# A change to a kernel

A Trainium2 kernel in Tile. Each change is traced through the code before it is run; then its result is given, and at the end why.

## The inputs

From the reference program:

~~~python
D_MODEL = 1024
BATCH = 1
SEQ = 256
DEPTH = 2
N_META = 16
BLOCK = 128
META_PAD = BLOCK - N_META
HEAD_DIM = 64
ROPE_THETA = 10000.0
NORM_EPS = 1e-6
NEG_INF = -1e30
SWA_HEADS = D_MODEL // (2 * HEAD_DIM)
SWA_KV_HEADS = SWA_HEADS // 4
SWA_GROUP = SWA_HEADS // SWA_KV_HEADS
SWA_WINDOW = 128
SWA_WIDTH = SWA_HEADS * HEAD_DIM
SWA_KV_WIDTH = SWA_KV_HEADS * HEAD_DIM
CONV_CHANNELS = D_MODEL // 2
CONV_WIDTH = 31
CONV_LN_EPS = 1e-5
SB_HEADS = D_MODEL // HEAD_DIM
SB_WIDTH = SB_HEADS * HEAD_DIM
AB_SPLITS = (SWA_WIDTH, SWA_KV_WIDTH, SWA_KV_WIDTH, SWA_WIDTH, 2 * CONV_CHANNELS, CONV_CHANNELS)
AB_IN = sum(AB_SPLITS)
AB_MIX = SWA_WIDTH + CONV_CHANNELS
SB_SPLITS = (SB_WIDTH, SB_WIDTH, SB_WIDTH, SB_WIDTH)
SB_IN = sum(SB_SPLITS)
N_EVEN = (DEPTH + 1) // 2
N_ODD = DEPTH // 2
N_EVEN_2 = (DEPTH + 1) // 2
N_ODD_2 = DEPTH // 2
EPS = 1e-6
GM_GROUPS = 4
GM_CH = D_MODEL // 8
GM_WIDTH = GM_GROUPS * GM_CH
GM_CHUNK = 128
POOL_WINDOWS = (2, 4, 8, 16)
def setup_inputs(seed=0):
    out = dict(first_inputs(seed))
    for name, value in second_inputs(seed + 1).items():
        if name != "x":
            out[name + "_2"] = value
    return out
def setup_inputs(seed=0):
    import zlib
    import numpy as np
    out = dict(_drawn_inputs(seed))
    spreads = {}
    factors = {'ab_sinks': 7.86,
     'ab_conv_ln_b': 3.14,
     'ada_b_2': 3.335,
     'norm_mix_2': 8.0,
     'norm_ffn_2': 43.177,
     'ev_g_v_2': 42.52,
     'ev_b_s_2': 30.042,
     'ev_pool_scale_2': 21.957,
     'od_lam_q1_2': 64.0,
     'od_lam_k1_2': 64.0,
     'od_lam_q2_2': 200.0,
     'od_lam_k2_2': 8.0,
     'od_g_sub_2': 200.0,
     'final_norm_2': 22.788}
    for name, (base, spread) in spreads.items():
        noise = np.random.default_rng([zlib.crc32(name.encode()), seed]).standard_normal(out[name].shape)
        drawn = base * np.exp(spread * noise) if base else spread * noise
        out[name] = __import__('jax').numpy.asarray(drawn.astype(out[name].dtype))
    for name, factor in factors.items():
        out[name] = (out[name] * factor).astype(out[name].dtype)
    return out
~~~

## The kernel

This version passes the check below. Parts that the changes do not touch are left out, as marked.

~~~python
from contextlib import ExitStack
import math
import numpy as np
import concourse.bass as bass
import concourse.tile as tile
from concourse import _compat, mybir
from concourse._compat import with_exitstack
from concourse.act_sets import SETS as _ACT_SETS
def _quiet(*args, **kwargs):
    pass
for _mod in (_compat, bass):
    for _name in ("log", "logger"):
# ... lines 13 to 28 left out
D = 1024
NX = 256
NM = 16
T1 = NX + NM
KC = D // P
NEG = -1.0e30
def _consts():
# ... lines 36 to 62 left out
    mm = np.full((P, NM), NEG, f)
    mm[:NM] = swa[:NM, :NM]
    c["mM"] = mm
# ... lines 66 to 70 left out
    xq = np.arange(NX) + NM
    kc = r + NM + P
    mc = np.where((r[:, None] >= 112) & (kc[:, None] < xq[None, -16:]), 0.0, NEG)
    c["sb"] = np.concatenate([np.where(r[:, None] < xq[None, :], 0.0, NEG),
                              np.where(r[:, None] + P < xq[None, 112:], 0.0, NEG), mc, mc], axis=1)
    c["causal"] = np.where(r[None, :] <= r[:, None], 0.0, NEG)
    c["tril_sT"] = (r[:, None] <= r[None, :]).astype(f)
    t = np.arange(NX)
    c["icnt"] = np.broadcast_to(
        np.stack([1.0 / np.minimum(t[:16] + 1, w) for w in (2, 4, 8, 16)])[None], (P, 4, 16))
    out, off = [], {}
    n = 0
    for name, a in c.items():
        a = np.ascontiguousarray(a, dtype=f).reshape(P, -1)
        off[name] = (n, a.shape[1])
        n += a.shape[1]
# ... lines 87 to 92 stand in the diff
        self.tc = tc
        self.nc = tc.nc
        self.a = aps
        self.const_d = const
        self.bgs = []
        self.pend = []
        self.follow = []
        self.hooks = []
        self.steps = []
        self.bg1 = []
        self.ns1 = 0.0
        self.debt = [0.0, 0.0]
        self.n_uid = 0
        self.cur_set = None
        self.pool_share = 0.5
        self.psum = ctx.enter_context(tc.tile_pool(name="psum", bufs=1, space=PSUM))
# ... lines 109 to 113 left out
    SETS = {"Exp": "natural_log_exp_and_others", "Ln": "natural_log_exp_and_others",
            "Sigmoid": "sigmoid_and_others", "Silu": "silu_and_others", "Sin": "silu_and_others",
            "Gelu": "gelu_and_others", "Sqrt": "sqrt_and_others"}
    def table(self, func):
        name = self.SETS[func]
        if self.cur_set != name:
            self.cur_set = name
            i = [n.name for n in _ACT_SETS].index(name)
            self.nc.scalar.add_instruction(mybir.InstLoadActFuncSet(
                name=self.nc.get_next_instruction_name(), act_func_set_id=i, ins=[], outs=[]))
    def act(self, out, in_, func, **kw):
        if func in self.SETS:
            self.table(func)
        self.nc.scalar.activation(out=out, in_=in_, func=getattr(ACTF, func), **kw)
    def mark(self, name):
        _MARKS.append((name, int(self.nc.get_next_instruction_name().split("-")[1])))
    BANKS = {"aux": 2, "s": 2, "mm": 4}
# ... lines 131 to 135 left out
    def tick(self, ns):
        for i, (lane, n) in enumerate(((self.bgs, ns), (self.bg1, self.ns1))):
# ... lines 138 to 215 left out
    def w_spec(self, w, cols, kc=KC):
        out = []
        for m0 in cols:
            def dma(raw, m0=m0):
                self.nc.sync.dma_start(
                    raw[:, :kc * 256].rearrange("p (k m) -> p k m", k=kc),
                    w[:, m0:m0 + 256].rearrange("(k p) m -> p k m", p=P))
            out.append(("w", dma, kc // 4))
        return out
    def o_spec(self, w, order=range(KC)):
        out = []
        order = list(order)
        for m0 in range(0, w.shape[1], 512):
            for i in range(0, len(order), 4):
# ... lines 230 to 235 left out
                out.append(("w", dma, 2))
        return out
    def u_spec(self, u):
        out = []
        for r0 in range(0, u.shape[0], 256):
# ... lines 241 to 245 left out
            out.append(("u", dma, 2))
        return out
    def v_spec(self, v):
        out = []
        for r0 in range(0, v.shape[0], 256):
# ... lines 251 to 254 left out
            out.append(("v", dma, 2))
        return out
    def after_unit(self, ns):
        for todo in (self.follow, self.pend):
            if todo is self.follow:
                self.follow = later = []
            else:
                self.pend = []
            for f in todo:
                g = f()
                if g is not None:
                    later.append(g)
        if self.hooks:
            self.hooks.pop(0)()
        if self.steps:
            try:
                next(self.steps[0])
            except StopIteration:
                self.steps.pop(0)
        self.tick(ns)
# ... lines 275 to 281 stand in the diff
            ps = [self.bank(tags[e % len(tags)]) for _ in range(2)]
            nu = kc // 4
            for j in range(nu):
                hi, lo = self.take()
                pw = ((hi, hhi), (lo, hhi), (hi, hlo))
                if e == 0:
                    order = [(pas, mm, kk) for kk in range(4) for pas in range(3) for mm in range(2)]
                else:
                    order = [(pas, mm, kk) for pas in range(3) for mm in range(2) for kk in range(4)]
                n_of = [0, 0]
                for pas, mm, kk in order:
                    w, x = pw[pas]
                    o = kk * 256 + mm * P
                    n_of[mm] += 1
                    nc.tensor.matmul(ps[mm][:, :T], w[:, o:o + P], x[:, j * 4 + kk, :T],
                                     start=(j == 0 and n_of[mm] == 1),
# ... lines 298 to 304 stand in the diff
        order = list(order)
        for e in range(n):
            ps = [self.bank("mm") for _ in range(4)]
            nu = len(order) // 2
            for j in range(nu):
                if e == 0 and need is not None:
                    need(j)
                hi, lo = self.take()
                for mm in range(4):
                    for pas, (w, x) in enumerate(((hi, hhi), (hi, hlo), (lo, hhi))):
                        for kk in range(2):
                            o = kk * 512 + mm * P
                            nc.tensor.matmul(ps[mm][:, :T], w[:, o:o + P], x[:, order[j * 2 + kk], :T],
                                             start=(j == 0 and pas == 0 and kk == 0),
                                             stop=(j == nu - 1 and pas == 2 and kk == 1))
                    if j == nu - 1:
                        g = consume(4 * e + mm, ps[mm][:, :T])
                        if g is not None:
                            self.follow.append(g)
                self.after_unit(ns)
# ... lines 325 to 328 left out
    def rsqrt(self, r, ss, n, eps, pool, tag):
        nc = self.nc
        w = r.shape[-1]
        self.act(r, ss, "Ln", scale=1.0 / n, bias=self.eps[:r.shape[0], eps:eps + 1])
# ... lines 333 to 363 left out
    def pre_norm(self, l, i):
        g = self.per.tile([P, KC], F32, name=self.uid("gain"))
# ... lines 366 to 368 left out
        s = mod[:, :8].unsqueeze(2).to_broadcast([P, KC, 2])
# ... lines 370 to 376 left out
    def scale(self, x, gain):
# ... lines 378 to 382 left out
        def f(c):
            self.act(self.h[0][:, c, :n], x[:, c, :], "Identity", scale=gain[:, c:c + 1])
            if c:
                low(c - 1)
            if c == KC - 1:
                low(c)
        return f
    def stats(self, x, T, pool, r):
        nc = self.nc
        sq = [pool.tile([P, 4, T], F32, name=self.uid("sq"), tag=f"sq{i}", bufs=1) for i in range(2)]
        def squares():
            self.act(sq[0], x[:, :4, :], "Square")
            self.act(sq[1], x[:, 4:, :], "Square")
        def tree():
            nc.vector.tensor_add(sq[0], sq[0], sq[1])
            nc.vector.tensor_add(sq[0][:, :2, :], sq[0][:, :2, :], sq[0][:, 2:, :])
            nc.vector.tensor_add(sq[0][:, 0, :], sq[0][:, 0, :], sq[0][:, 1, :])
        def total():
# ... lines 401 to 407 stand in the diff
        sc = self.scratch
        xin = sc[:, 256:2304].rearrange("p (t d) -> p t d", t=2)
        mt = sc[:NM, 2304:3328]
        vr0, vr, ar, self.cwr = sc[:8, 3328:3456], sc[:85, :P], sc[:104, P:2 * P], sc[:124, 3456:3584]
        rows = [("ab_pre_norm", a["ab_pre_norm"][0], 8), ("ab_post_norm", a["ab_post_norm"][0], 8),
                ("sb_pre_norm", a["sb_pre_norm"][0], 8), ("sb_post_norm", a["sb_post_norm"][0], 8),
                ("norm_mix0", a["norm_mix_2"][0], 8), ("norm_mix1", a["norm_mix_2"][1], 8),
                ("norm_ffn0", a["norm_ffn_2"][0], 8), ("norm_ffn1", a["norm_ffn_2"][1], 8),
                ("final_norm", a["final_norm_2"], 8),
                ("conv_b", a["ab_conv_b"][0], 4), ("conv_ln_g", a["ab_conv_ln_g"][0], 4),
                ("conv_ln_b", a["ab_conv_ln_b"][0], 4), ("ev_g_v", a["ev_g_v_2"][0], 4),
                ("pool_scale", a["ev_pool_scale_2"][0], 4), ("g_sub", a["od_g_sub_2"][0], 1)]
        self.vec = per.tile([P, 93], F32, name="vec")
        self.adab = per.tile([P, 104], F32, name="adab")
        self.cact = per.tile([P, KC], F32, name="cact")
        self.mod = [per.tile([P, 48], F32, name=f"mod{l}") for l in range(2)]
        self.h = [per.tile([P, KC, T1], F32R, name=f"h{i}") for i in range(2)]
# ... lines 425 to 446 left out
        ps = self.bank("aux")
# ... lines 448 to 450 left out
        for c in range(KC):
            ps = self.bank("mm")
# ... lines 453 to 464 left out
        def vectors():
# ... lines 466 to 471 left out
            self.follow.append(out)
        self.vectors = vectors
    def ada(self, l, half, raw_at, acc_at, row, nbuf):
# ... lines 475 to 485 left out
        def total(p):
# ... lines 487 to 494 left out
        for n in range(12):
# ... lines 496 to 498 left out
            for k in range(4):
# ... lines 500 to 508 left out
                if k == 2 and k4 == 0 and p:
                    total(p - 1)
                yield 660.0
        yield 1320.0
        total(5)
# ... lines 514 to 517 left out
        ps = self.aux_ps()
# ... lines 519 to 539 left out
    def ab_specs(self):
# ... lines 541 to 543 left out
        return (self.w_spec(a["ab_w_in"][0], cols) + out[:1] + self.w_spec(a["ab_w_pw2"][0], [0, 256], kc=4) + out[1:])
    def post_in(self, y, acc, gain, T, pool):
        nc = self.nc
        last = {}
        def consume(m, ps):
            self.act(y[:, m, :], ps, "Identity", scale=gain[:, m:m + 1])
            sq = acc
            if m:
                sq = pool.tile([P, T], F32, name=self.uid("psq"), tag="psq", bufs=2)
            self.act(sq, ps, "Square")
            if m:
                if m > 1:
                    nc.vector.tensor_add(acc, acc, last[m - 1])
                last[m] = sq
            if m == KC - 1:
                nc.vector.tensor_add(acc, acc, sq)
        return consume
    def post_r(self, acc, T, pool):
        ps = self.bank("aux")
# ... lines 563 to 566 left out
    def ab_layer(self, pool):
        nc, a, T = self.nc, self.a, T1
# ... lines 569 to 584 left out
        ch = pool.tile([P, KC, T], F32R, name="cat_hi")
        cl = pool.tile([P, KC, T], F32R, name="cat_lo")
# ... lines 587 to 591 left out
        def conv_w():
# ... lines 593 to 598 left out
            self.follow.append(out)
        self.hooks += self.stats(self.xT, T, pool, r) + [conv_w]
# ... lines 601 to 632 left out
        def rope(ps, dst, last=None):
# ... lines 634 to 668 left out
        def consume(m, ps):
            if m < 4 or 10 <= m < 14:
                half, c = divmod(m % 10, 4)
                half, c, isa = m // 10, 2 * (m // 10) + m % 2, (m % 10) // 2
                if not isa:
                    nc.vector.tensor_mul(sg[:, c, :], ps, r)
                    self.act(sg[:, c, :], sg[:, c, :], "Sigmoid")
                    nc.gpsimd.tensor_mul(sg[:, c, :], sg[:, c, :], r)
                else:
                    nc.vector.tensor_mul(up[:, c, 30:], ps, sg[:, c, :])
                    if c == 3:
                        h = (K3 + 32) // 2
                        self.bg1.append(conv_pool(3, K3, (cv[:, 3, :], part[:, 1, :])))
                        self.bgs.append(taps((3, K3, h, part[:, 2, :]), (3, h, 31, part[:, 3, :])))
                    elif c == 2:
                        self.bgs.append(taps((2, 0, 16, cv[:, 2, :]), (2, 16, 31, part[:, 0, :])))
                    elif c == 1:
                        self.bgs.append(taps((0, 0, 31, cv[:, 0, :]), (1, 0, 31, cv[:, 1, :])))
                return
            if m == 4:
                return rope(ps, kr, keys)
            if m == 5:
                return vals(ps)
            if m < 10:
                if m == 9:
                    self.pool_share = 1.0
                return rope(ps, qr[:, m - 6, :], (lambda: self.steps.append(att())) if m == 9 else None)
            nc.vector.tensor_mul((ga if m < 18 else gb)[:, (m - 14) % 4, :], ps, r)
        qts = [(0, NM, NM, mM), (NM, P, NM + P, mA), (NM + P, P, T, mB)]
        kts = [(0, NM), (NM, P), (NM + P, P)]
        def att():
# ... lines 700 to 709 left out
            def scores(qi, hs):
                q0, nq, nk, mask = qts[qi]
                out = []
                for par in range(2):
# ... lines 714 to 719 left out
                    out.append((ps, mine))
# ... lines 721 to 795 left out
            late = []
            for step in plan:
                todo, late = late, []
                for f in todo:
                    f()
                for f, *args in step:
                    g = f(*args)
                    if g is not None:
                        late.append(g)
                yield
        def layer_norm(rest):
            sq = pool.tile([P, 4, T], F32, name="lnsq", tag="sq0")
            rl = pool.tile([P, T], F32, name="lnr")
            def total(x):
# ... lines 810 to 813 left out
            def mean():
# ... lines 815 to 818 left out
                ps = total(cv)
# ... lines 820 to 823 left out
            def var():
                ps = total(sq)
# ... lines 826 to 832 left out
                    self.split(zh[:, c, :], zl[:, c, :], z)
                self.act(gb, gb, "Silu")
            return [mean, var]
        def c_out(m, ps):
            t = pool.tile([P, T], F32, name=self.uid("co"), tag="ao", bufs=2)
            nc.vector.tensor_mul(t, ps, gb[:, m, :])
            self.split(ch[:, 4 + m, :], cl[:, 4 + m, :], t)
        def need(j):
            if j == 0:
                while self.steps or self.follow or self.pend:
                    self.after_unit(800.0)
                self.drain()
                self.hooks += layer_norm(None)
            if j == 2:
                self.flush()
                self.mark('ab_pw2')
# ... lines 849 to 855 stand in the diff
        sq = pool.tile([P, T], F32, name="absq", tag="vT")
        self.linear_o(2, (ch, cl), T, self.post_in(y, sq, self.v["ab_post_norm"], T, pool), need=need)
        self.mark('ab_post')
        r2 = self.post_r(sq, T, pool)
        nxt = self.scale(self.xT, self.v["sb_pre_norm"])
        for c in range(KC):
            t = pool.tile([P, T], F32, name=self.uid("pt"), tag="hn", bufs=3)
            nc.vector.tensor_mul(t, y[:, c, :], r2)
            nc.gpsimd.tensor_add(self.xT[:, c, :], self.xT[:, c, :], t)
            nxt(c)
    def sb_specs(self):
        a = self.a
        cols = ([2048 + 256 * e for e in range(4)] + [c for e in range(4) for c in (256 * e, 1024 + 256 * e)]
                + [3072 + 256 * e for e in range(4)])
        return self.w_spec(a["sb_w_in"][0], cols) + self.o_spec(a["sb_w_out"][0])
    def sb_layer(self, pool):
        nc, a, T = self.nc, self.a, T1
# ... lines 873 to 875 left out
        q = tl([P, KC, NX], "sbq")
        qC = tl([P, KC, 32], "sbqC")
        k = tl([P, KC, T], "sbk")
        vs = [tl([P, D], f"sbv{i}") for i in range(3)]
        go = tl([P, KC, NX], "sbgo")
        oh = pool.tile([P, KC, NX], F32R, name="sbo_hi")
        ol = pool.tile([P, KC, NX], F32R, name="sbo_lo")
# ... lines 883 to 885 left out
        self.hooks += self.stats(self.xT, T, pool, r)
# ... lines 887 to 892 left out
        def consume(m, ps):
            if m < 8:
                vt = pool.tile([P, T], F32, name=self.uid("vt"), tag="vt", bufs=2)
                nc.vector.tensor_mul(vt, ps, r)
                def turn():
                    tp = self.bank("aux")
                    for i, k0 in enumerate((0, P, NM + P)):
                        nc.tensor.transpose(tp[:, i * P:(i + 1) * P], vt[:, k0:k0 + P], self.ident)
                    def out():
                        for i in range(3):
                            if i == 1:
                                self.act(vs[i][:, m * P:(m + 1) * P], tp[:, i * P:(i + 1) * P], "Copy")
                            else:
                                nc.vector.tensor_copy(vs[i][:, m * P:(m + 1) * P], tp[:, i * P:(i + 1) * P])
                    return out
                return turn
            if m < 24:
                e, i = divmod(m - 8, 4)
                c = 2 * e + i % 2
                if i < 2:
                    nc.vector.scalar_tensor_tensor(out=q[:, c, :], in0=ps[:, NM:], scalar=0.125, in1=r[:, NM:],
                                                   op0=ALU.mult, op1=ALU.mult)
                    for j in range(2):
                        nc.vector.tensor_copy(qC[64 * j:64 * j + 64, c, 16 * j:16 * j + 16],
                                              q[64 * j:64 * j + 64, c, NX - 16:])
                else:
                    nc.vector.tensor_mul(k[:, c, :], ps, r)
                    if m == 11:
                        self.steps.append(self.sb_attention(pool, tri, mask, q, qC, k, vs, values))
            else:
                c = m - 24
                t = pool.tile([P, NX], F32, name=self.uid("g"), tag="g", bufs=2)
                nc.vector.tensor_mul(t, ps[:, NM:], r[:, NM:])
                if c in here:
                    self.act(t, t, "Silu")
                    gated(c, go[:, c, :], t)
                else:
                    self.act(go[:, c, :], t, "Silu")
                    here.add(c)
        def values(c, op):
            if c in here:
                gated(c, op, go[:, c, :])
            else:
# ... lines 936 to 942 stand in the diff
        self.mark('sb_out')
        self.nxt = self.enter(0, 0) if self.chain else None
        sq = tl([P, NX], "sbsq")
        self.linear_o(2, (oh, ol), NX, self.post_in(y, sq, self.v["sb_post_norm"], NX, pool), ns=1320)
        r2 = self.post_r(sq, NX, pool)
        for c in range(KC):
            t = pool.tile([P, NX], F32, name=self.uid("pt"), tag="pt", bufs=3)
            nc.vector.tensor_mul(t, y[:, c, :], r2)
            nc.gpsimd.tensor_add(self.x2[:, c, :], self.xT[:, c, NM:], t)
            if self.nxt is not None:
                self.nxt(c)
    def sb_attention(self, pool, tri, mask, q, qC, k, vs, values):
        nc = self.nc
        NA, NB = NX, 144
        NE = NA + NB
        zps, zt, es, sps, rps = {}, {}, {}, {}, {}
# ... lines 959 to 968 left out
        def z_out(hd):
# ... lines 970 to 975 left out
            self.act(e, e, "Ln", bias=self.ones[:, 0:1])
# ... lines 977 to 1028 left out
    def ev_layer(self, pool):
        nc, a, T = self.nc, self.a, NX
# ... lines 1031 to 1052 left out
        ch = pool.tile([P, KC, T], F32R, name="ycat_hi")
        cl = pool.tile([P, KC, T], F32R, name="ycat_lo")
        for t in (pz, *pp):
            nc.gpsimd.memset(t[:, :, :pad], 0.0)
        def ws_turn():
# ... lines 1058 to 1063 left out
            self.follow.append(out)
        def center():
# ... lines 1066 to 1071 left out
                self.act(sq, z, "Square", accum_out=var[:, n:n + 1])
        def norm_v():
            self.rsqrt(rv, var, 512, 0, pool, "v")
            for n in range(2):
                nc.vector.tensor_scalar(out=vz[:, n, :], in0=vz[:, n, :], scalar1=rv[:, n:n + 1], scalar2=None,
                                        op0=ALU.mult)
        def gates(g0):
            sp = self.bank("s")
            for g in (g0, g0 + 1):
                for n in range(2):
                    o = ((g - g0) * 2 + n) * P
                    nc.tensor.matmul(sp[:, o:o + P], vz[:, n, g * P:(g + 1) * P], wsT[:, g, :], start=True, stop=True)
            def out():
                for g in (g0, g0 + 1):
                    o = (g - g0) * 2 * P
                    nc.vector.scalar_tensor_tensor(
                        out=sv[:, g], in0=sp[:, o:o + 2 * P].rearrange("p (n t) -> p n t", n=2),
# ... lines 1089 to 1098 stand in the diff
            nc.vector.tensor_copy(b, ps[:, T:T + 1])
            t = pool.tile([P, T], F32, name=self.uid("sb"), tag="sb", bufs=4)
            nc.vector.tensor_mul(t, ps[:, :T], r)
            return t, b
        def pooled(g, t, b):
            z = pz[:, g, :]
            self.act(z[:, pad:], t, "Identity", bias=b)
            cur = z
            w = 2 << g
            for k in range(g + 1):
                oth = pp[k % 2][:, g % 2, :]
                nc.vector.tensor_add(oth[:, pad:], cur[:, pad:], cur[:, pad - (1 << k):pad + T - (1 << k)])
                cur = oth
            d = p0[:, g, :]
            nc.vector.scalar_tensor_tensor(out=d, in0=cur[:, pad:], scalar=1.0 / w, in1=z[:, pad:],
                                           op0=ALU.mult, op1=ALU.subtract)
            nc.vector.tensor_mul(d[:, :pad], cur[:, pad:2 * pad], icnt[:, g, :])
# ... lines 1116 to 1127 left out
        def consume(m, ps):
            t, b = scale_bias(ps)
            if 4 <= m < 8:
                return pooled(m - 4, t, b)
            self.act(t, t, "Gelu", bias=b)
            if m < 4:
                def turn():
                    tp = self.bank("aux")
                    for n in range(2):
                        nc.tensor.transpose(tp[:, n * P:(n + 1) * P], t[:, n * P:(n + 1) * P], self.ident)
                    def out():
                        nc.vector.tensor_copy(vz[:, :, m * P:(m + 1) * P],
                                              tp[:, :T].rearrange("p (n c) -> p n c", n=2))
                    return out
                return turn
            g = m - 8
# ... lines 1144 to 1150 stand in the diff
        self.linear_o(2, (ch, cl), T, self.residual(g1, nxt), self.EV_ORDER, ns=1320)
    def residual(self, g, nxt=None):
        def consume(m, ps):
            self.nc.vector.scalar_tensor_tensor(out=self.x2[:, m, :], in0=ps, scalar=g[:, m:m + 1],
                                                in1=self.x2[:, m, :], op0=ALU.mult, op1=ALU.add)
            if nxt is not None:
                nxt(m)
        return consume
    def od_specs(self):
        a = self.a
        cols = [c for e in range(4) for c in (256 * e, 1024 + 256 * e)] + [2048 + 256 * e for e in range(4)]
        return self.w_spec(a["od_w_in_2"][0], cols) + self.o_spec(a["od_w_out_2"][0])
    def angles(self, pool):
        nc = self.nc
        tl = lambda name, dt=F32: pool.tile([P, NX], dt, name=name, tag="ang_" + name, bufs=1)
        inv = self.cload(pool, "inv2")
# ... lines 1167 to 1170 left out
        def reduce():
            nc.vector.memset(hp, math.pi / 2)
            nc.vector.tensor_copy(ang, pi)
            nc.vector.tensor_scalar(out=ang, in0=ang, scalar1=inv, scalar2=None, op0=ALU.mult)
            magic = 12582912.0
            nc.vector.tensor_scalar(out=kf, in0=ang, scalar1=1.0 / (2 * math.pi), scalar2=magic,
                                    op0=ALU.mult, op1=ALU.add)
            nc.vector.tensor_scalar(out=kf, in0=kf, scalar1=magic, scalar2=None, op0=ALU.subtract)
            rest = 2 * math.pi
            for i in range(4):
                if i < 3:
                    q = 2.0 ** (math.floor(math.log2(rest)) - 7)
                    part = math.floor(rest / q) * q
                else:
                    part = float(np.float32(rest))
                rest -= part
                nc.vector.scalar_tensor_tensor(out=ang, in0=kf, scalar=-part, in1=ang, op0=ALU.mult, op1=ALU.add)
            lim = 3.1415925
            nc.vector.tensor_scalar(out=ang, in0=ang, scalar1=lim, scalar2=-lim, op0=ALU.min, op1=ALU.max)
        def table():
            self.act(sin, ang, "Sin")
            self.act(kf, ang, "Abs")
            self.act(cos, kf, "Sin", scale=-1.0, bias=hp)
        return cos, sin, reduce, table
    def od_layer(self, pool):
        nc, a, T = self.nc, self.a, NX
# ... lines 1197 to 1199 left out
        r = tl([P, T], "r")
        rot = self.cload(pool, "rot")
        causal = self.cload(pool, "causal")
        cos, sin, reduce, table = self.angles(pool)
        lv = tl([P, 4, 64], "lv")
        for i, n in enumerate(("q1", "k1", "q2", "k2")):
            nc.sync.dma_start(lv[:, i, :], a[f"od_lam_{n}_2"][0].partition_broadcast(P))
        lam = tl([P, 2], "lam")
        lm = tl([P, 2, 64], "lm")
        lv4 = lv.rearrange("p (m two) d -> p m two d", two=2)
        gs = tl([P, 1], "gs")
        def lambdas():
            nc.vector.tensor_mul(lm, lv4[:, :, 0, :], lv4[:, :, 1, :])
            nc.vector.tensor_reduce(out=lam, in_=lm, axis=AX.X, op=ALU.add)
            self.act(lam, lam, "Exp")
            nc.vector.tensor_sub(lam[:, 0:1], lam[:, 0:1], lam[:, 1:2])
# ... lines 1216 to 1223 stand in the diff
        oh = pool.tile([P, KC, T], F32R, name="odo_hi")
        ol = pool.tile([P, KC, T], F32R, name="odo_lo")
        def rope(dst, t, last):
            rp = self.bank("aux")
            nc.tensor.matmul(rp[:, :T], rot, t, start=True, stop=True)
            nc.gpsimd.tensor_mul(dst, t, cos)
            def out():
                t2 = pool.tile([P, T], F32, name=self.uid("rt"), tag="rt", bufs=2)
                nc.vector.tensor_mul(t2, rp[:, :T], sin)
                nc.gpsimd.tensor_add(dst, dst, t2)
                if last is not None:
                    self.bgs.append(att(last))
            return out
        def turn(c, t):
            tp = self.bank("aux")
            for n in range(2):
                nc.tensor.transpose(tp[:, n * P:(n + 1) * P], t[:, n * P:(n + 1) * P], self.ident)
            def out():
                nc.vector.tensor_copy(vv[:, :, c * P:(c + 1) * P], tp[:, :T].rearrange("p (n c) -> p n c", n=2))
                if c % 2:
                    self.bgs.append(values(c // 2))
            return out
        def consume(m, ps):
            b = pool.tile([P, 1], F32, name=self.uid("b"), tag="b", bufs=4)
            nc.vector.tensor_copy(b, ps[:, T:T + 1])
            t = pool.tile([P, T], F32, name=self.uid("sb"), tag="sb", bufs=4)
            nc.vector.tensor_mul(t, ps[:, :T], r)
            self.act(t, t, "Identity", bias=b)
            if m < 16:
                e, i = divmod(m, 4)
                c = 2 * e + i % 2
                return lambda: rope((q if i < 2 else k)[:, c, :], t, e if i == 3 else None)
            return lambda: turn(m - 16, t)
        aT = {}
        def att(e):
# ... lines 1259 to 1261 left out
            for qt in range(2):
                nk = P * (qt + 1)
                pss = []
                for mp in range(2):
# ... lines 1266 to 1270 left out
                    pss.append(ps[:, :2 * nk].rearrange("p (h k) -> p h k", h=2))
# ... lines 1272 to 1308 left out
        def values(e):
            op = self.bank("s")
            at = aT.pop(e)
            for qt in range(2):
                for i in range(2):
                    hd = 2 * e + i
                    for kt in range(qt + 1):
                        nc.tensor.matmul(op[:, (2 * qt + i) * P:(2 * qt + i + 1) * P], at[:, i, qt + kt, :],
                                         vv[:, kt, hd * P:(hd + 1) * P], start=(kt == 0), stop=(kt == qt))
# ... lines 1318 to 1333 left out
            yield 1300.0
            tp = self.bank("s")
            for i in range(2):
                for qt in range(2):
                    nc.tensor.transpose(tp[:, i * T + qt * P:i * T + (qt + 1) * P], o[:, 2 * qt + i, :], self.ident)
            yield 1300.0
            tv = tp.rearrange("p (h t) -> p h t", h=2)
            sl = slice(2 * e, 2 * e + 2)
            self.act(oh[:, sl, :], tv, "Identity", scale=gs)
            nc.vector.scalar_tensor_tensor(out=ol[:, sl, :], in0=tv, scalar=gs, in1=oh[:, sl, :].bitcast(F32),
                                           op0=ALU.mult, op1=ALU.subtract)
            done[0] = e + 1
        done = [0]
        def need(j):
            while done[0] <= j:
                if self.bgs:
                    self.debt[0] = 1.0
# ... lines 1351 to 1357 stand in the diff
    def peer_specs(self, l):
        a = self.a
        return (self.w_spec(a["peer_w_q_2"][l].rearrange("d h k -> d (h k)"), range(0, 2048, 256))
                + self.u_spec(a["peer_u_2"][l]) + self.v_spec(a["peer_v_2"][l]))
    def peer(self, l, after=None):
        nc, a, T = self.nc, self.a, NX
        tc = self.tc
        with ExitStack() as st:
            big = st.enter_context(tc.tile_pool(name=f"slots{l}", bufs=1))
            NA = 96
            slots = big.tile([P, NA * NX], F32, name=f"slots{l}")
            self.slots = slots
            def sc(o, n, dt=None):
                v = slots[:, o:o + n]
                return v if dt is None else v.bitcast(dt)
            gain, sh, g2 = self.norm
# ... lines 1374 to 1381 left out
            pu = st.enter_context(tc.tile_pool(name=f"pu{l}", bufs=1))
            def top16(jobs, ns):
                for x, m, ix in jobs:
                    nc.vector.max(out=m[:, 0:8], in_=x)
                yield ns
                for x, m, ix in jobs:
                    nc.vector.max_index(out=ix[:, 0:8], in_max=m[:, 0:8], in_values=x)
                yield ns
                for x, m, ix in jobs:
                    nc.vector.match_replace(out=x, in_to_replace=m[:, 0:8], in_values=x, imm_value=-3.0e38)
                yield ns
                for x, m, ix in jobs:
                    nc.vector.max(out=m[:, 8:16], in_=x)
                yield ns
                for x, m, ix in jobs:
                    nc.vector.max_index(out=ix[:, 8:16], in_max=m[:, 8:16], in_values=x)
                yield ns
# ... lines 1399 to 1402 left out
            with ExitStack() as s2:
# ... lines 1404 to 1414 left out
                def key_turn(g):
                    tp = self.bank("aux")
                    for i in range(4):
                        nc.tensor.transpose(tp[:, i * P:(i + 1) * P], keys[:, 4 * g + i, :], self.ident)
                    def out():
                        self.act(keysT[:, 4 * g:4 * g + 4, :], tp.rearrange("p (h n) -> p h n", h=4), "Copy")
                    self.follow.append(out)
                def h2_chunks(c0):
                    for c in range(c0, c0 + 2):
                        t = pool.tile([P, T], F32, name=self.uid("hn"), tag="hn", bufs=2)
                        nc.vector.scalar_tensor_tensor(out=t, in0=self.x2[:, c, :], scalar=gain[:, c:c + 1], in1=r,
                                                       op0=ALU.mult, op1=ALU.mult)
                        self.act(h2[:, c, :], t, "Identity", bias=sh[:, c:c + 1])
                    if c0 == 6:
                        nc.scalar.dma_start(self.dr_h[l].rearrange("(c p) t -> p c t", p=P), h2)
                def h2_back():
                    for i in range(4):
                        nc.scalar.dma_start(hp[32 * i:32 * i + 32], self.dr_h[l][256 * i:256 * i + 256]
                                            .rearrange("(b p) t -> p b t", p=32))
# ... lines 1434 to 1445 stand in the diff
                    nc.vector.tensor_copy(b, ps[:, T:T + 1])
                    qs = pool.tile([P, T], F32, name=self.uid("qs"), tag="qs", bufs=4)
                    nc.vector.tensor_mul(qs, ps[:, :T], r)
                    self.act(qs, qs, "Identity", bias=b)
                    def score():
                        for t in range(2):
                            if m % 4 == 0:
                                sps[t] = self.bank("s")
                            nc.tensor.matmul(sps[t][:, (m % 4) * P:(m % 4 + 1) * P], qs[:, t * P:(t + 1) * P],
                                             keysT[:, m, :], start=True, stop=True)
                        if m % 4 == 3:
                            return out
                    def out():
                        for t in range(2):
                            self.act(sco[t][m // 4].rearrange("p h n -> p (h n)"), sps[t], "Copy")
                        self.bgs.append(level1(m // 4))
                        if m == 15:
                            self.bgs.append(level2())
                    return score
# ... lines 1465 to 1544 left out
                todo = {"ab": 0, "mm": 0, "out": 0}
# ... lines 1546 to 1567 left out
                def gate_out(g):
# ... lines 1569 to 1571 left out
                    for buf, i0, i1 in ((slots, 0, NA), (slotb[0], NA, P)):
                        sl = buf.rearrange("p (i t) -> p t i", t=T)[:, 4 * g:4 * g + 4, :]
                        parts.append((sl, i0, min(max(n, i0), i1), i1))
# ... lines 1575 to 1581 left out
                def gates_out():
                    while todo["out"] * 2 + 2 <= todo["mm"]:
                        gate_out(todo["out"])
                        todo["out"] += 1
                def gates_mm():
                    while todo["mm"] < todo["ab"]:
                        gate_mm(todo["mm"])
                        todo["mm"] += 1
                def gates_ab(n):
                    while n > 0 and todo["ab"] < NH:
                        gate_ab(todo["ab"])
                        todo["ab"] += 1
                        n -= 1
                def gelu(i, ps):
                    n = state["g"]
                    sl = slot(i)
                    if n:
                        tmp = pu.tile([P, T], F32, name=self.uid("gtmp"), tag="gtmp", bufs=1)
                        self.act(tmp[:, :n], ps[:, :n], "Gelu")
                        nc.vector.tensor_mul(sl[:, :n], sl[:, :n], tmp[:, :n])
# ... lines 1602 to 1608 stand in the diff
                for i in range(P):
                    gates_out()
                    hi, lo = self.take()
                    ps = self.bank("mm")
                    for pas, (w, x) in enumerate(((hi, hh), (hi, hl), (lo, hh))):
                        for c in range(KC):
                            nc.tensor.matmul(ps[:, :T], w[:, c * P:(c + 1) * P], x[:, c, :],
                                             start=(pas == 0 and c == 0), stop=(pas == 2 and c == KC - 1))
                    gates_mm()
                    if self.pend or self.follow or self.hooks:
                        self.after_unit(0.0)
                        assert i < 8
                    elif not slotb:
                        pq.close()
                        bigb = st.enter_context(tc.tile_pool(name=f"slotsb{l}", bufs=1))
                        slotb.append(bigb.tile([P, (P - NA) * NX], F32, name=f"slotb{l}"))
# ... lines 1625 to 1647 left out
            with ExitStack() as s2:
                pool = pu
                outs = [self.bank("mm") for _ in range(4)]
# ... lines 1651 to 1655 left out
                if after is not None:
                    self.use_ps("aux")
                    self.bgs.append(after)
# ... lines 1659 to 1667 left out
                for i in range(P):
# ... lines 1669 to 1672 left out
                    order = [(pas, c) for pas in range(3) for c in range(KC)]
# ... lines 1674 to 1683 left out
                for c in range(KC):
                    self.residual(g2, nxt)(c, out(c))
    def final(self, pool, out):
        nc, T = self.nc, NX
        r = self.rstd(self.x2, KC, T, D, 0, pool)
        o = pool.tile([P, 2, D], F32, name="o")
        for c in range(KC):
# ... lines 1691 to 1700 left out
def _build(ctx, tc, aps, const, out, stage=99, dbg=None):
# ... lines 1702 to 1705 left out
    def phase(name):
        st = ExitStack()
        return st, st.enter_context(tc.tile_pool(name=name, bufs=1))
# ... lines 1709 to 1726 left out
    k.xT = p1.tile([P, KC, T1], F32, name="xT")
    k.setup()
    if stage in (1, 2, 99):
        st, pool = phase("ab")
        k.ab_layer(pool)
        st.close()
        if stage > 1:
            with ExitStack() as st:
                pool = st.enter_context(tc.tile_pool(name="sb", bufs=1))
                if stage == 99:
                    k.bgs.append(ada0)
# ... lines 1738 to 1742 left out
    if stage in (3, 4, 99):
        k.mark('ev')
        st, pool = phase("ev")
        if stage != 99:
            k.use_ps("aux")
            for _ in ada0:
                pass
        if not k.chain:
            nxt = k.enter(0, 0)
            for c in range(KC):
                nxt(c)
        k.ev_layer(pool)
        st.close()
# ... lines 1756 to 1758 left out
    if stage in (5, 99):
        k.mark('od')
        st, pool = phase("od")
        if stage == 5:
            k.use_ps("aux")
            for _ in k.ada_pool(1):
                pass
        if not k.chain:
            nxt = k.enter(1, 0)
            for c in range(KC):
                nxt(c)
        k.od_layer(pool)
        st.close()
    if stage == 99:
        k.peer(1)
        k.mark('fin')
        st, pool = phase("fin")
        k.final(pool, out)
        st.close()
# ... lines 1778 to 1797 left out
~~~

## The check

Each version is built for the chip and then run in the instruction-level simulator with its race detector on. The run must end, and the outputs must be finite and agree with the reference within bounds. A version can fail by a data race, a semaphore race, a deadlock, NaN or inf, wrong values, a read of memory that it has not written, or a refusal by the build. The simulator fills memory that was never written with NaN and refuses most reads of bytes that still belong to an earlier tile. Tile gives a tile its slot at its first write; tiles of one tag take their slots in the order in which the code first writes them, while other ready work may be reordered; a deadlock over slots is found when the kernel is built.

## Change 1, to the kernel above

~~~diff
--- before.py
+++ after.py
@@ -87,6 +87,8 @@
         out.append(a)
     return np.ascontiguousarray(np.concatenate(out, axis=1)), off
 _CONST, _COFF = _consts()
+def nothing():
+    pass
 class _Kernel:
     def __init__(self, ctx, tc, aps, const):
         self.ctx = ctx
@@ -275,7 +277,7 @@
     def flush(self):
         while self.pend or self.follow or self.hooks:
             self.after_unit(0)
-    def linear(self, n, h, T, consume, kc=KC, ns=1600, tags=("mm",)):
+    def linear(self, n, h, T, consume, kc=KC, ns=1600, tags=("mm",), late=False):
         nc = self.nc
         hhi, hlo = h
         for e in range(n):
@@ -298,7 +300,8 @@
                                      stop=(j == nu - 1 and n_of[mm] == 12))
                 self.after_unit(ns)
             for mm in range(2):
-                self.pend.append(lambda m=2 * e + mm, t=ps[mm]: consume(m, t[:, :T]))
+                f = lambda m=2 * e + mm, t=ps[mm]: consume(m, t[:, :T])
+                self.pend.append((lambda f=f: f) if late and e == 0 else f)
     def linear_o(self, n, h, T, consume, order=range(KC), ns=1600, need=None):
         nc = self.nc
         hhi, hlo = h
@@ -401,7 +404,11 @@
             ps = self.bank("aux")
             nc.tensor.matmul(ps[:, :T], self.ones, sq[0][:, 0, :], start=True, stop=True)
             self.rsqrt(r, ps[:, :T], D, 0, pool, "")
-        return [lambda: (squares(), tree()), total]
+        def first():
+            squares()
+            self.table("Ln")
+            tree()
+        return [first, nothing, total]
     def setup(self):
         nc, per, a = self.nc, self.per, self.a
         self.x2 = per.tile([P, KC, NX], F32, name="x2")
@@ -849,7 +856,7 @@
                 self.linear(2, (zh, zl), T, c_out, kc=4, tags=("aux", "s"))
                 self.flush()
         self.ns1 = 1300.0
-        self.linear(11, self.h, T, consume, ns=2500)
+        self.linear(11, self.h, T, consume, ns=2500, late=True)
         self.pool_share = 0.5
         self.mark('ab_out')
         y = sc[:, :KC * T].rearrange("p (c t) -> p c t", c=KC)
@@ -936,7 +943,7 @@
                 self.act(go[:, c, :], op, "Copy")
                 here.add(c)
         self.use_ps("s")
-        self.linear(16, h, T, consume, ns=1980)
+        self.linear(16, h, T, consume, ns=1980, late=True)
         while self.pend or self.follow or self.steps:
             self.after_unit(0.0)
         y = pool.tile([P, KC, NX], F32, name="sby", tag="sbq")
@@ -1089,10 +1096,8 @@
                         scalar=self.v["ev_g_v"][:, g:g + 1],
                         in1=bs[:, g, :].unsqueeze(1).to_broadcast([P, 2, P]), op0=ALU.mult, op1=ALU.add)
             self.follow.append(out)
-        def nothing():
-            pass
         st = self.stats(self.x2, T, pool, r)
-        self.hooks += [st[0], st[1], nothing, ws_turn, nothing, nothing, center, norm_v, nothing,
+        self.hooks += st + [ws_turn, nothing, nothing, center, norm_v, nothing,
                        lambda: gates(0), lambda: gates(2)]
         def scale_bias(ps):
             b = pool.tile([P, 1], F32, name=self.uid("b"), tag="b", bufs=4)
@@ -1144,7 +1149,7 @@
             nc.vector.tensor_mul(t, t, sv[:, g].rearrange("p n t -> p (n t)"))
             self.split(ch[:, g, :], cl[:, g, :], t)
         self.use_ps("s")
-        self.linear(6, h, T + 2, consume, ns=1320)
+        self.linear(6, h, T + 2, consume, ns=1320, late=True)
         self.mark('ev_out')
         assert not self.bgs
         nxt = self.enter(0, 1) if self.chain else None
@@ -1216,8 +1221,7 @@
             nc.vector.tensor_scalar(out=lam[:, 0:1], in0=lam[:, 0:1], scalar1=lam_init, scalar2=None, op0=ALU.add)
             nc.vector.tensor_scalar(out=gs, in0=self.v["g_sub"], scalar1=1.0 - lam_init, scalar2=None, op0=ALU.mult)
         st = self.stats(self.x2, T, pool, r)
-        self.hooks += [st[0], lambda: (table(), st[1]()), lambdas]
-        reduce()
+        self.hooks += st + [reduce, lambda: (table(), lambdas())]
         q = tl([P, KC, T], "odq")
         k = tl([P, KC, T], "odk")
         vv = tl([P, 2, D], "odv")
@@ -1351,7 +1355,7 @@
                     self.tick(0.0)
                 else:
                     self.after_unit(0.0)
-        self.linear(12, h, T + 2, consume, ns=2600)
+        self.linear(12, h, T + 2, consume, ns=2600, late=True)
         self.mark('od_out')
         nxt = self.enter(1, 1) if self.chain else None
         self.linear_o(2, (oh, ol), T, self.residual(g1, nxt), ns=2600, need=need)
@@ -1434,12 +1438,10 @@
                 def h2_split(c0):
                     for c in range(c0, c0 + 4):
                         self.split(hh[:, c, :], hl[:, c, :], hp[:, c, :])
-                def nothing():
-                    pass
                 st2 = self.stats(self.x2, T, pool, r)
                 kt = [lambda g=g: key_turn(g) for g in range(4)]
                 hc = [lambda c=c: h2_chunks(c) for c in (0, 2, 4, 6)]
-                self.hooks += [st2[0], lambda: (st2[1](), kt[0]()), hc[0], hc[1], kt[1], hc[2], hc[3], nothing, kt[2],
+                self.hooks += [st2[0], st2[1], lambda: (st2[2](), kt[0]()), hc[0], hc[1], kt[1], hc[2], hc[3], kt[2],
                                nothing, h2_back, nothing, kt[3], nothing, lambda: h2_split(0), lambda: h2_split(4)]
                 def consume(m, ps):
                     b = pool.tile([P, 1], F32, name=self.uid("b"), tag="b", bufs=4)
@@ -1602,7 +1604,7 @@
                     if n < T:
                         self.act(sl[:, n:], ps[:, n:T], "Gelu")
                     state["u"] = i + 1
-                self.linear(8, h, T + 2, consume, ns=2400)
+                self.linear(8, h, T + 2, consume, ns=2400, late=True)
                 prev = None
                 self.mark('U')
                 due = 0.0
~~~

### Trace

1. Hunks in order.
- Module level: `nothing` becomes a global function.
- `linear` gains `late=False`. With `late and e == 0`, the pended entry is `(lambda f=f: f)`, which affects the "mm" banks of the first pair.
- `stats` returns `[first, nothing, total]` instead of two entries, and `first` adds `self.table("Ln")`.
- ab and sb: `late=True` on the main `linear`.
- ev: the local `nothing` is removed, the hook list becomes `st + [ws_turn, ...]`, and `late=True` is added.
- od: hooks become `st + [reduce, lambda: (table(), lambdas())]`, the inline `reduce()` is gone, and `late=True` is added. Tiles written: `ang`, `kf`, `hp`, `cos`, `sin`, `lm`, `lam`, `gs`.
- peer: the local `nothing` is removed, the hook list is reordered, and `late=True` is added.

2. What does the wrapper do in `after_unit`? The order is: `self.follow`, then `self.pend`, then one hook, then one step, then `tick`. Each non-None return goes to `later`, which is the new `self.follow`. With kc=8, `nu = kc // 4` is 2, so there are two units per e; call them e0j0, e0j1, e1j0 and so on.
- The e=0 entries are appended after e0j1.
- At e1j0 the pend pass calls the wrapper, which returns `f`, and `f` goes to follow.
- At e1j1 the follow pass runs `consume(0)` and `consume(1)`.
- Whatever these return runs in the follow pass of e2j0.
- The e=1 entries are unwrapped: `consume(2)` and `consume(3)` run in the pend pass of e2j0.

3. Does the delay let an "mm" bank be taken again before its reader is traced? `BANKS` gives four. e=0 takes two and e=1 the other two. e=2 asks for the first pair at the start of its body, after e1j1, where consume 0 and 1 have already been traced. The readers therefore precede the new writers in code order. The default arguments `m=2 * e + mm, t=ps[mm]` and `f=f` are bound at definition, so no late binding occurs.

4. Is `r` written before its first reader? Hooks pop one per unit: `first` at e0j0, `nothing` at e0j1, `total` at e1j0. `consume(0)` reads `r` at e1j1. `total` is traced one unit earlier, and its write of `r` gives Tile the ordering edge. For ab, sb, ev and peer this closes.

5. Is `self.table("Ln")` inside `first` harmful? "Ln" is in `SETS`, and `cur_set` is updated, so any later function of another set reloads. `total` reaches `act(r, ss, "Ln")`, which calls `table` again if the set changed in between. The Trainium skill's ScalarE page says that a function missing from the active set gives wrong results without a fault; `act` checks `cur_set` in traced order before each `SETS` function. The functions traced by name alone here ("Square") sit before the load, and the page lists such cheap functions as filler in every set. Nothing in the printed lines breaks.

6. ab: `conv_w` moves from hook index 2 (e1j0) to index 3 (e1j1), and its `out` runs in the follow pass of e2j0. The first `taps` is queued by `consume(3)` (c == 1), in the pend pass of e2j0, after that follow pass. The conv weights are still traced first. In the old order `conv_w` also came after consume 0 and 1 within one unit, so its place relative to the `sg` writes is unchanged.

7. sb: tag "vt" has two slots. `consume(0)` and `consume(1)` write them at e1j1; `turn` for both runs in the follow pass of e2j0; `consume(2)` writes the third in the pend pass of the same unit. The transposes that read the old slots come first. The `out`s of 0 and 1 run in the follow pass of e2j1, ahead of turns 2 and 3, which stand later in that list, so the two "aux" banks have their readers traced before reuse.

8. ev: the old list had st0, st1, nothing, ws_turn; the new one has first, nothing, total, ws_turn. From index 3 on the positions are equal. `center` is index 6, at e3j0. `vz` from m=3: consume at e2j0, turn at e2j1, `out` in the follow pass of e3j0, before the hook. For m=0: consume at e1j1, turn at e2j0, `out` at e2j1. All four columns are in place for `center`.

9. peer: `(total, key_turn(0))` is index 2, e1j0, and its `out` writes `keysT` in follow at e1j1. `score` for m=0 comes from the consume of e1j1 and runs at e2j0. kt[1] is index 5, e2j1, with `out` at e3j0; m=4 scores at e3j1. kt[2] keeps index 8. The count is still 16 hooks for 16 units. Closed by these positions.

10. od: does every reader of `cos` and `sin` follow the hook that writes them? The list is index 0 `first` (e0j0), 1 `nothing` (e0j1), 2 `total` (e1j0), 3 `reduce` (e1j1), 4 `(table(), lambdas())` (e2j0). The writers are `self.act(sin, ang, "Sin")` and `self.act(cos, kf, "Sin", scale=-1.0, bias=hp)`, only inside `table`.
The reader: `consume(0)` at e1j1 returns `lambda: rope((q if i < 2 else k)[:, c, :], t, ...)`, since m=0 < 16. That lambda is in follow and runs at e2j0. `rope` traces `nc.gpsimd.tensor_mul(dst, t, cos)` at once.
Within e2j0 the follow pass runs before `self.hooks.pop(0)()`. So `rope` for m=0 and m=1 is traced before `table()`.

11. Could an earlier drain of the hooks rescue this? Between `self.hooks += st + [...]` and `self.linear(12, ...)` the printed lines define functions and tiles; no `after_unit` or `flush` appears. Hooks already queued would only push `table` later. Before the change `table()` was index 1, e0j1, and rope for m=0 ran at e1j1, so the order held. Now `late` moves rope by one unit and the new hook list moves `table` by three. The middle units do not matter: `sin` is read in `out` at e2j1, after the hook, so only `cos` for m=0 and m=1 is read early.

12. What does the early read meet? Lines 1167 to 1170 are left out, but they lie in `angles`, whose printed part writes `cos` only in `table`. Tile orders by code order, so the multiply has no producer to wait for, and the later ACTIVATE becomes a write after that read. The bytes of `cos` are then unwritten, or still an earlier tile's.

13. Weighing: only od fails, on every schedule, because the dependency is missing from code order itself. The consequence met first is the read of an unwritten `cos`; NaN in `q` would come behind it. A refusal or a slot cycle at build time over the tile that has no write before its read is a lesser possibility. The forecast is a read of memory never written.

Verdict before the run: it reads memory that it has not written, or goes out of bounds (chance of passing: 4 in 100).

### Result

The version read memory that it had not written, or went out of bounds.

~~~text
RuntimeError: Attempt to read data for sbuf tensor cos_16482 (id: 1952) accessed memory that's potentially conflicting with
  - slots0_4800 (line 1372, 
~~~

## Trying a fix

Steps 10 to 12 found it: `cos_16482` (id 1952) is read at e2j0, before `table()` writes it. Line 1372 belongs to `slots0_4800`, the earlier owner of the bytes; the message is cut there. `reduce` can fill the gap hook, putting `table()` at e1j1.

~~~diff
--- before.py
+++ after.py
@@ -1222,5 +1222,5 @@
             nc.vector.tensor_scalar(out=gs, in0=self.v["g_sub"], scalar1=1.0 - lam_init, scalar2=None, op0=ALU.mult)
         st = self.stats(self.x2, T, pool, r)
-        self.hooks += st + [reduce, lambda: (table(), lambdas())]
+        self.hooks += [st[0], reduce, st[2], lambda: (table(), lambdas())]
         q = tl([P, KC, T], "odq")
         k = tl([P, KC, T], "odk")
~~~

`reduce` runs at e0j1, `total` at e1j0 and `table()` at e1j1, so `cos` and `sin` are written before the first `rope` at e2j0, and `r` before `consume(0)`. `lambdas` stays with `table()`, well ahead of attention. The Ln and Sin sets reload through `act`. "sb" slots and "aux" banks keep readers before reuse. The remaining risk is a left-out line or a fault in the layers not yet reached, such as the second `peer`. Chance of passing: 88 in 100.

The patched version passed the check.

The pass confirms that `table()` at e1j1 comes early enough, and the patch cures the fault: the multiply now has a producer to wait for. The patched version was not run on a chip. In od it gives up the empty gap hook and the place of `reduce` after `total`; the longer `stats` list and `late=True` stay. The run tested the hunks together, so none is proven alone.

## Why change 1 failed

Tile orders accesses as the code writes them, so a read traced ahead of its write does not wait for that write. That rule decides the case; which of the two is traced first comes from the pass order in `after_unit`.

Before the change `lambda: (table(), st[1]())` at index 1 protected these lines.

A chip would be harmed too (not run): by the code, two chunks of `q` would be multiplied by whatever those bytes hold.

The trace in hindsight. The forecast was right. Step 10 decided it; step 12 named an earlier tile's bytes as one of two cases, and the message confirms that one.

Step 11 is false in "no `after_unit` or `flush` appears": `need`, printed between those lines, contains `self.after_unit(0.0)`. It is only defined there and is passed to the later `linear_o`, so the conclusion stands.

Step 5 counts "Square" among the filler functions by inference; the case does not turn on it. Step 12 notes left-out lines in `angles`; the result agrees with its reading. The build doubt in step 13 is settled: the failure is a refused read.

To carry over. When a change moves hooks and delayed consumers in one unit-driven queue, recount the unit and the pass within it for each producer and its first reader. Two that fall in the same unit are ordered by the pass order, here follow before hooks.
